# A change to a kernel

A Trainium2 kernel in raw Bass. Each change is traced through the code before it is run; then its result is given, and at the end why.

## The inputs

From the reference program:

~~~python
D_MODEL = 1024
BATCH = 1
SEQ = 256
DEPTH = 1
CHUNK = 64
EPS = 1e-6
GLA_HEADS = 4
GLA_DK = 128
GLA_DV = 128
GLA_LOWRANK = 16
GLA_TAU = 16.0
GLA_QK = GLA_HEADS * GLA_DK
GLA_V = GLA_HEADS * GLA_DV
SGU_GROUPS = 4
SGU_GROUP_DIM = 128
SGU_BLOCK = 128
SGU_W = SGU_GROUPS * SGU_GROUP_DIM
PEER_HEADS = 8
PEER_DKEY = 256
PEER_NKEYS = 128
PEER_TOPK = 16
PEER_EXPERTS = PEER_NKEYS * PEER_NKEYS
PEER_TOKEN_BLOCK = 128
IN_COLS = (GLA_QK, GLA_QK, GLA_V, GLA_V, GLA_LOWRANK, SGU_W, SGU_W, D_MODEL, D_MODEL)
IN_WIDTH = sum(IN_COLS)
ATTN_HEADS = 8
ATTN_QK_DIM = 32
ATTN_V_DIM = 2 * ATTN_QK_DIM
ATTN_WIDTH = ATTN_HEADS * ATTN_V_DIM
Q_BLOCK = 128
SSM_HEADS = 16
SSM_HEAD_DIM = 64
SSM_WIDTH = SSM_HEADS * SSM_HEAD_DIM
SSM_GROUPS = 2
SSM_HEADS_PER_GROUP = SSM_HEADS // SSM_GROUPS
SSM_STATE = 128
CONV_WIDTH = 4
CHUNK_2 = 128
MIX_WIDTH = ATTN_WIDTH + SSM_WIDTH
D_FF = 2816
Q_COLS = ATTN_HEADS * 2 * ATTN_QK_DIM
K_COLS = ATTN_HEADS * 2 * ATTN_QK_DIM
def setup_inputs(seed=0):
    out = dict(first_inputs(seed))
    for name, value in second_inputs(seed + 1).items():
        if name != "x":
            out[name + "_2"] = value
    return out
def setup_inputs(seed=0):
    import zlib
    import numpy as np
    out = dict(_drawn_inputs(seed))
    spreads = {}
    factors = {'gla_norm_g': 7.925,
     'sgu_ln_g': 11.824,
     'sgu_ln_b': 11.82,
     'sgu_b': 8.311,
     'lambda_q1_2': 8.0,
     'lambda_k1_2': 6.248,
     'lambda_k2_2': 45.925,
     'attn_subln_g_2': 3.068,
     'conv_b_2': 3.429,
     'ffn2_post_g_2': 3.571,
     'norm2_g': 2.829}
    for name, (base, spread) in spreads.items():
        noise = np.random.default_rng([zlib.crc32(name.encode()), seed]).standard_normal(out[name].shape)
        drawn = base * np.exp(spread * noise) if base else spread * noise
        out[name] = __import__('jax').numpy.asarray(drawn.astype(out[name].dtype))
    for name, factor in factors.items():
        out[name] = (out[name] * factor).astype(out[name].dtype)
    return out
~~~

## The kernel

This version passes the check below. Parts that the changes do not touch are left out, as marked.

~~~python
import math
from contextlib import ExitStack
import concourse.bass as bass
from concourse import mybir
P = 128
T, D = 256, 1024
NT, NK = T // P, D // P
RING = 3
PART = 1024
ITEM = 2 * PART
NBUF = 3
EPS = 1e-6
# ... lines 13 to 15 left out
SPARSE = 96
# ... lines 17 to 24 left out
PICKS = SPARSE
# ... lines 26 to 46 left out
S_WA, S_WB, S_WO, S_WQ, S_EXP = (4 * n for n in (10, 11, 12, 14, 18))
S_FFA = S_EXP
S_MIX = S_FFA + 3 * NF
# ... lines 50 to 124 left out
assert _parts == S_FFA
# ... lines 126 to 160 left out
PART_BUF = [p % NBUF for p in range(S_END)]
# ... lines 162 to 166 left out
T_PART = {"n1": -3, "ya": S_WA - 9, "yb": S_WA, "mg": S_WO - 1, "n2": S_WQ - 1, "idx": S_EXP - 1, "ext": S_EXP - 1,
          "ffa": S_FFA - 2, "mix": S_MIX - 2, "dtt": S_MIX + 1, "xs": S_AK - 1, "bm": S_AK - 1, "pt": S_ZZ + 4, "att": S_WM - 1,
# ... lines 169 to 200 left out
def program(nc, x, panels1, experts, peer_u, peer_v, ffa, panels2, ffb, cols, conv_cols, w_low, w_gate_up, w_sgu, k12,
# ... lines 202 to 210 left out
    with ctx:
# ... lines 212 to 217 left out
        whi = sb("whi", [P, NBUF, PART], f32r)
        wlo = sb("wlo", [P, NBUF, PART], f32r)
        hi_plain = nc.alloc_sbuf_tensor_at("hi_plain", [P, NBUF, PART], f32, offset=weights_at)
        lo_plain = nc.alloc_sbuf_tensor_at("lo_plain", [P, NBUF, PART], f32, offset=weights_at + 4 * NBUF * PART)
# ... lines 222 to 304 left out
        HS, AS = cut(PICKS), cut(PICKS)
        ROWS = cut(PICKS).bitcast(u32)
        GATES = Cut(TAIL_AT)(PICKS)
# ... lines 308 to 351 left out
        GATHERED = [t[:, b, :] for t in (hi_plain, lo_plain) for b in range(NBUF)]
        slot_ready = [sem(f"slot_ready{s}") for s in range(RING)]
        part_hi, part_lo, part_used = sem("part_hi"), sem("part_lo"), sem("part_used")
# ... lines 355 to 360 left out
        main_done = sem("main_done")
# ... lines 362 to 376 left out
        row_used, row_gelu, dots_done = sem("row_used"), sem("row_gelu"), sem("dots_done")
# ... lines 378 to 443 left out
        def round_part(act, p):
            wait_loaded(act, item_of(p))
            if p >= NBUF:
# ... lines 447 to 460 left out
        def _(sp):
# ... lines 462 to 497 left out
            stream(FFA0, FFI, ffa, S_FFA)
# ... lines 499 to 506 left out
        def _(pool):
# ... lines 508 to 537 left out
            for n in range(2 * PICKS):
                if n >= BUFS:
                    pool.wait_ge(row_used, n - BUFS + 1)
                pool.indirect_dma_start(
                    out=GATHERED[n % BUFS], out_offset=None, in_=(peer_u, peer_v)[n // PICKS][:, :],
                    in_offset=bass.IndirectOffsetOnAxis(ap=ROWS[:, n % PICKS:n % PICKS + 1], axis=0))\
# ... lines 544 to 562 left out
        def _(pe):
# ... lines 564 to 869 left out
            pe.wait_ge(row_used, 2 * PICKS)
# ... lines 871 to 947 left out
            feed_forward(S_FFA, 0, [f"fa{i}" for i in range(4)], between=lambda: (turn_back(2), turn_back(3)))
# ... lines 949 to 1069 left out
        def _(act):
            steps = [0]
            parts = [0]
            def split_to(p):
                for q in range(parts[0], p + 1):
                    round_part(act, q)
                parts[0] = max(parts[0], p + 1)
# ... lines 1077 to 1130 left out
            def warm_root(i):
                act.activation(warm[i], ident[:, 0:1], ACT.Sqrt)
# ... lines 1133 to 1155 left out
            warm_root(0)
# ... lines 1157 to 1199 left out
            warm_root(4)
            tiles = [X[:, tt, :] for tt in range(NT)]
            squares = XN.rearrange("p t d -> p (t d)")
            for hf in range(2):
                for tt in range(NT):
                    n = 2 * tt + hf
                    if hf:
                        split_to(S_WQ + tt)
                    read_out(act, f"ho{2 * hf + tt}")
                    act.activation(squares[:, 512 * n:512 * n + 512], X[:, tt, 512 * hf:512 * hf + 512], ACT.Square,
                                   accum_out=nst[:, 1, n:n + 1]).then_inc(norm_sq, 1)
                    if hf:
                        tile_root(1, tt, 3 + tt)
            stream_hi("n2")
            act.dma_start(XROWS[:, 0, :], row_post[4:5, :].broadcast_to([P, D])).then_inc(row_in, 16)
            for k in range(NK):
                if k % 2 == 0:
                    t_read_wait(act, T_AT["n2"] + k // 2)
                last = act.activation(XF[:, k, :], t_bank("n2", k // 2)[:, T * (k % 2) + SPARSE:T * (k % 2) + T], ACT.Copy,
                                      scale=col("norm2", k))
            last.then_inc(xf_ready, 1)
            for h in range(PEER_H + 1):
                if h < PEER_H:
                    b = take(f"wq{h}")
                    read_done(act.activation(QP[:, 2 * h:2 * h + 2, :], b.rearrange("p (c t) -> p c t", c=2),
                                             ACT.Copy))
                if h:
                    b = take(f"sc{h - 1}")
                    read_done(act.activation(SC[:, :, 2 * h - 2:2 * h, :].rearrange("p t a k -> p a t k"),
                                             b.rearrange("p (a t k) -> p a t k", a=2, t=NT), ACT.Copy))
            def early_gelu(n):
                act.wait_ge(h_done, n + 1)
                act.activation(G[:, n, :], ps[:, EARLY_BANK[n % 4], 0:TD], ACT.Gelu_apprx_tanh).then_inc(gelu_done, 1)
            for n in range(FIRST):
                early_gelu(n)
                if n == FIRST // 5:
                    act.wait_ge(xrow_ready, 1)
                    act.wait_ge(rows_ready, 1)
                    for m in (1, 2):
                        act.activation(XROWS[0:SPARSE, m, :], XROWS[0:SPARSE, 0, :], ACT.Copy)
                    for m in range(3):
                        last = act.activation(XROWS[SPARSE:P, m, :], XROWS[32 * m:32 * m + 32, 0, :], ACT.Copy)
                    last.then_inc(xrows_ready, 1)
                if n == FIRST - 5:
                    act.wait_ge(top_shift, 1)
                    act.activation(GS, GS, ACT.Exp).then_inc(top_exp, 1)
            turned_pair("idx", 1)
            act.activation(gT, t_bank("idx", 1)[:, 0:T], ACT.Copy).then_inc(t_read[1], 1)
            t_read_wait(act, T_AT["idx"] + 1)
            def gate_scale(g, b):
                act.wait_ge(hot_ready, g + 1)
                for j in range(ONES):
                    t = SPARSE + g * ONES + j
                    last = act.activation(ONE2[:, b, j, :], ONE2[:, b, j, :], ACT.Copy, scale=gT[:, t:t + 1])
                last.then_inc(one_scaled, 1)
            def gate_copy(g, b):
                act.wait_ge(gate_mm, g + 1)
                src = ps[:, 4 + 2 * b:6 + 2 * b, :].rearrange("p k (j c) -> p c (k j)", j=4)
                act.activation(G[:, FIRST + BESIDE:, ONES * g:ONES * g + ONES], src[:, FIRST + BESIDE:], ACT.Copy)\
                   .then_inc(gate_out, 1)
            def beside_gelu(n):
                act.wait_ge(h_done, FIRST + n + 1)
                act.activation(ps[:, beside_bank(n), 0:TD], ps[:, beside_bank(n), 0:TD], ACT.Gelu_apprx_tanh).then_inc(gelu_done, 1)
            gate_scale(0, 0)
            for g in range(GROUPS):
                beside_gelu(3 * g)
                beside_gelu(3 * g + 1)
                if g + 1 < GROUPS:
                    gate_scale(g + 1, (g + 1) % 2)
                beside_gelu(3 * g + 2)
                gate_copy(g, g % 2)
            for n in range(BESIDE, BESIDE + LATE):
                beside_gelu(n)
            act.activation(SEL[0:SPARSE], ident[0:SPARSE, 0:SPARSE], ACT.Copy)
            act.activation(SEL[SPARSE:P], ident[64:SPARSE, 0:SPARSE], ACT.Copy).then_inc(sel_made, 1)
            for i in range(PICKS // 32):
                act.wait_ge(dots_done, i + 1)
                c = slice(32 * i, 32 * i + 32)
                act.activation(HS[:, c], HS[:, c], ACT.Gelu_apprx_tanh).then_inc(row_gelu, 1)
            act.wait_ge(row_used, PICKS + 65)
# ... lines 1280 to 1288 stand in the diff
                   .then_inc(turned_first, 1)
            stream_hi("ffa", range(2))
            for j in range(2, 4):
                act.wait_ge(turned_second, j - 1)
                stream_hi("ffa", [j])
            def back(j):
# ... lines 1295 to 1300 stand in the diff
            norm_roots(3)
            def mixing_loads():
                act.dma_start(PG, row_post[1:2, :].broadcast_to([P, D])).then_inc(post_in, 16)
                act.dma_start(WD, w_dt).then_inc(mix_in, 16)
                act.dma_start(CONV, conv_cols).then_inc(mix_in, 16)
                act.dma_start(SMALL, row_small.rearrange("(o a) n -> o a n", o=1).broadcast_to([P, 3, SSM_H]))\
                   .then_inc(mix_in, 16)
                act.dma_start(LAM, row_lam.rearrange("(o a) n -> o a n", o=1).broadcast_to([P, 4, AT_D]))\
                   .then_inc(mix_in, 16)
            def feed_forward(s0, base):
                def silu(f, b):
                    act.wait_ge(gate_sum, f + (base + 1))
                    act.activation(HID[:, b, :], HID[:, b, :], ACT.Silu).then_inc(silu_done, 1)
                used = NF - 1 if base else 0
                counted = FFB_COUNT if base else FFA_COUNT
                split_to(s0 + 4)
                silu(0, 0)
                split_to(s0 + 7)
                silu(1, 1)
                if base:
                    act.dma_start(PG, row_post[3:4, :].broadcast_to([P, D])).then_inc(post_in, 16)
                else:
                    mixing_loads()
                with act.Fori(1, NF // 2 - 2, 1) as i:
                    for s in range(2):
                        f, p = i * 2 + s, s0 + 2 + 3 * s
                        for j in range(3):
                            q = p + j
                            wait_loaded(act, item_of(q), i * 16)
                            if j == 0:
                                act.wait_ge(part_used, f + (counted + 1))
                            elif j == 1:
                                act.wait_ge(gu_done, f + (base + 1))
                            else:
                                act.wait_ge(fa_used, f + used)
                            act.activation(whi[:, buf(q), :], half(item_of(q), q % 2), ACT.Copy)\
                               .then_inc(part_hi, 1)
                        silu(f, s)
                parts[0] = s0 + 3 * NF - 10
                split_to(s0 + 3 * NF - 9)
                silu(NF - 4, 0)
                split_to(s0 + 3 * NF - 7)
                silu(NF - 3, 1)
                split_to(s0 + 3 * NF - 4)
                silu(NF - 2, 0)
                split_to(s0 + 3 * NF - 2)
                silu(NF - 1, 1)
                split_to(s0 + 3 * NF - 1)
                if not base:
                    split_to(S_MIX)
            feed_forward(S_FFA, 0)
            products_of = lambda name: ([bank(f"{name}{i}") for i in range(4)],
                                        [lambda i=i: arrived(act, f"{name}{i}") for i in range(4)])
            warm_root(2)
            tile_stats(4, *products_of("fa"))
            split_to(S_MIX + 1)
            stream_hi("mix")
            norm_stats(5, tiles, [lambda: act.wait_ge(x_half, 2), lambda: act.wait_ge(x_new, 4)])
            act.dma_start(PG, row_post[2:3, :].broadcast_to([P, D])).then_inc(post_in, 16)
            def conv_first(j):
                split_to(S_XB + 2 * j + 4)
                read_out(act, f"xb{j}")
                for c in range(2 * j, 2 * j + 2):
                    last = act.activation(XBC[:, c, :], XRAW[:, c, CONVW - 1:], ACT.Identity,
                                          scale=CONV[:, c, CONVW - 1:CONVW], bias=CONV[:, c, CONVW:CONVW + 1])
                last.then_inc(conv_begun, 1)
            def conv_act(j):
                act.wait_ge(conv_out, j + 1)
                act.activation(XBC[:, 2 * j:2 * j + 2, :], XBC[:, 2 * j:2 * j + 2, :], ACT.Silu).then_inc(conv_silu, 1)
            def to_tokens(j):
                turned_pair("xs", j)
                b = t_bank("xs", j).rearrange("p (k t n) -> p t k n", k=2, t=NT)
                dst = XS[:, :, T * j:T * j + T].rearrange("p t (k n) -> p t k n", k=2)
                act.activation(dst, b, ACT.Copy).then_inc(t_read[(T_AT["xs"] + j) % 2], 1)
            conv_first(0)
            act.wait_ge(dt_abs, 1)
            link(act.activation(DU, DU, ACT.Exp, scale=-1.0))
            act.activation(SMALL[:, 1, :], SMALL[:, 1, :], ACT.Exp)
            act.wait_ge(lam_sum, 1)
            act.activation(LS[:, 2:4], LS[:, 0:2], ACT.Exp).then_inc(lam_exp, 1)
# ... lines 1381 to 1429 left out
            warm_root(3)
# ... lines 1431 to 1445 left out
            warm_root(0)
# ... lines 1447 to 1459 left out
            warm_root(1)
# ... lines 1461 to 1465 left out
        def _(dve):
            steps = [0]
            parts = [0]
            def split_to(p):
                for q in range(parts[0], p + 1):
                    if not pooled(q):
                        rest_part(dve, q)
                parts[0] = max(parts[0], p + 1)
# ... lines 1474 to 1726 left out
            def dots_to(n):
                n = min(n, PICKS)
                for k in range(dots[0], n):
# ... lines 1730 to 1732 left out
                    dve.tensor_tensor_reduce(u, u, XROWS[:, k // 32, :], 1.0, 0.0, ALU.mult, ALU.add, HS[:, k:k + 1])\
                       .then_inc(row_used, 1)
                    if k % 32 == 31:
                        dve.wait_ge(row_used, k + 1)
                        dve.sem_inc(dots_done, 1)
                dots[0] = n
            def row_sum(k):
                v = gathered(PICKS + k)
# ... lines 1741 to 1743 left out
                if k:
                    dve.wait_ge(row_used, PICKS + k)
# ... lines 1746 to 1752 left out
                ins.then_inc(row_used, 1)
# ... lines 1754 to 1787 left out
            first, second, own = I1S[:, 0, :], I2S[:, 0, :], slice(0, SPARSE)
            dve.scalar_tensor_tensor(ROWS[own], first[own, own], float(NKEYS), second[own, own], ALU.mult, ALU.add)
            for m in range(3):
                part = slice(32 * m, 32 * m + 32)
                ins = dve.scalar_tensor_tensor(ROWS[SPARSE:P, part], first[part, SPARSE:P], float(NKEYS), second[part, SPARSE:P],
                                               ALU.mult, ALU.add)
            ins.then_inc(rows_ready, 1)
            for i in range(PEER_H // 2):
                top_heads(i, 1)
                dots_to(6 * i + 6)
            best = BEST.rearrange("p t (h k) -> p (t h) k", h=PEER_H)
            gs = GS.rearrange("p t (h k) -> p (t h) k", h=PEER_H)
            dve.tensor_tensor(gs, best, best[:, :, 0:1].broadcast_to([P, NT * PEER_H, TOPK]), ALU.subtract)\
               .then_inc(top_shift, 1)
            picks(1)
            dots_to(28)
            dve.wait_ge(top_exp, 1)
            pst = PST.rearrange("p t h -> p (t h)")
            link(dve.tensor_reduce(pst, gs, AX, ALU.add))
            link(dve.reciprocal(pst, pst))
            dve.tensor_tensor(gs, gs, pst.unsqueeze(2).broadcast_to([P, NT * PEER_H, TOPK]), ALU.mult)\
               .then_inc(sel_ready, 1)
            dve.wait_ge(sel_ready, 1)
            gates = GS[:, 0, :]
            dve.tensor_copy(GATES[own], gates[own, own])
            for m in range(3):
                part = slice(32 * m, 32 * m + 32)
                dve.tensor_copy(GATES[SPARSE:P, part], gates[part, SPARSE:P])
            turned_pair("idx", 0)
            dve.tensor_copy(i1T, t_bank("idx", 0)[:, 0:T])
            link(dve.tensor_copy(i2T, t_bank("idx", 0)[:, T:2 * T]))
            dve.sem_inc(t_read[0], 1)
            t_read_wait(dve, T_AT["idx"] + 1)
            def gate_times(g, b):
                dve.wait_ge(gate_out, g + 1)
                src = ps[:, 4 + 2 * b:6 + 2 * b, :].rearrange("p k (j c) -> p c (k j)", j=4)[:, 0:FIRST + BESIDE]
                gates = G[:, 0:FIRST + BESIDE, ONES * g:ONES * g + ONES]
                dve.tensor_tensor(gates, gates, src, ALU.mult).then_inc(gate_mul, 1)
            def beside_times(n):
                dve.wait_ge(gelu_done, FIRST + n + 1)
                slot = G[:, FIRST + n, :]
                dve.tensor_tensor(slot, slot, ps[:, beside_bank(n), 0:TD], ALU.mult).then_inc(beside_done, 1)
            def hots(out, idx, g, n):
                shape = [P, n, P]
                t = SPARSE + g * ONES
                return dve.tensor_tensor(out, IOTA.unsqueeze(1).broadcast_to(shape),
                                         idx[:, t:t + n].unsqueeze(2).broadcast_to(shape), ALU.is_equal)
            def one_hots(g, b):
                if g >= 2:
                    dve.wait_ge(gate_mm, g - 1)
                hots(ONE2[:, b], i2T, g, ONES).then_inc(hot_ready, 1)
                hots(ONE1[b], i1T, g, ONES).then_inc(one_ready, 1)
            dve.wait_ge(pool_const, 1)
            dve.wait_ge(beside_ones, 1)
            dve.wait_ge(main_done, MAIN_AT["wq7"] + 1)
            one_hots(0, 0)
            for g in range(GROUPS):
                if g + 1 < GROUPS:
                    one_hots(g + 1, (g + 1) % 2)
                if g:
                    dve.wait_ge(gate_mul, g)
                for n in range(3 * g, 3 * g + 3):
                    beside_times(n)
                dots_to(28 + 3 * g + 3)
                dve.wait_ge(beside_done, 3 * g + 3)
                gate_times(g, g % 2)
            dve.wait_ge(gate_mul, GROUPS)
            for n in range(BESIDE, BESIDE + LATE):
                dve.wait_ge(gate_out, GROUPS)
                beside_times(n)
                dots_to(28 + 3 * GROUPS + 2 * (n - BESIDE + 1) // 3)
            for i in range(PICKS // 32):
                dots_to(max(dots[0], 32 * i + 32))
                dve.wait_ge(row_gelu, i + 1)
                c = slice(32 * i, 32 * i + 32)
                ins = dve.tensor_tensor(AS[:, c], HS[:, c], GATES[:, c], ALU.mult)
            link(ins)
            for k in range(PICKS):
                row_sum(k)
                if k == 80:
# ... lines 1868 to 1874 stand in the diff
                   .then_inc(turned_second, 1)
            stream_lo("ffa")
            dve.wait_ge(final_in, 16)
            for tt in range(NT):
                dve.wait_ge(t_done, T_AT["ext"] + 2 * tt + 2)
                dve.wait_ge(norm_sq, sum(NORM_PARTS[:2]) + tt + 1)
                b = T_BANK[T_AT["ext"] + 2 * tt]
                dve.tensor_tensor(XN2[:, tt, :], ps[:, b:b + 2, :].rearrange("p a c -> p (a c)"), FG, ALU.mult)\
                   .then_inc(yf_ready, 1)
            dve.wait_ge(yf_ready, NT)
            dve.sem_inc(t_read[0], 4)
            dve.sem_inc(x_new, 1)
            def first_scales():
                norm_root(2)
                mean, first, second = nst[:, 1, 4:6], nst[:, 0, 8:10], nst[:, 1, 8:10]
                link(dve.tensor_tensor(mean, first, first, ALU.mult))
                dve.wait_ge(norm_sq, sum(NORM_PARTS[:4]))
                dve.tensor_tensor(mean, mean, nst[:, 1, 0:2], ALU.mult).then_inc(norm_ms, 1)
                norm_root(3)
                dve.tensor_tensor(second, second, first, ALU.mult).then_inc(rs_ready, 1)
            def feed_forward(s0, base):
                used = NF - 1 if base else 0
                def hidden_step(f, n):
                    dve.wait_ge(dve_hidden, f * 5 + (5 * base + n))
                def gate_reduce(f, b):
                    dve.wait_ge(gu_done, f + (base + 1))
                    dve.tensor_reduce(HID[:, b, :], ps[:, 6 - 2 * b].rearrange("p (a t) -> p t a", a=2), AX, ALU.add)\
                       .then_inc(dve_hidden, 1)
                def gate_scale(f, b, scales=RSB, reduced=1):
                    hidden_step(f, reduced)
                    dve.tensor_tensor(HID[:, b, :], HID[:, b, :], scales, ALU.mult).then_inc(gate_sum, 1)
                def gate_add(f, b):
                    gate_reduce(f, b)
                    gate_scale(f, b)
                def up_reduce(f, b, wait_used=True):
                    if wait_used or f or base:
                        dve.wait_ge(fa_ready, f + base)
                    dve.tensor_reduce(HAf, ps[:, 7 - 2 * b].rearrange("p (a t) -> p t a", a=2), AX, ALU.add)\
                       .then_inc(dve_hidden, 1)
                def up_product(f, b):
                    hidden_step(f, 2)
                    dve.tensor_tensor(HAf, HAf, RSB, ALU.mult).then_inc(dve_hidden, 1)
                    hidden_step(f, 3)
                    dve.wait_ge(silu_done, f + (base + 1))
                    dve.tensor_tensor(HAf, HID[:, b, :], HAf, ALU.mult).then_inc(dve_hidden, 1)
                def up_parts(f, b, wait_used=True, copied=5):
                    hidden_step(f, 4)
                    if wait_used:
                        dve.wait_ge(fa_used, f + (used - 1))
                    dve.tensor_copy(HAh[:, b, :], HAf).then_inc(dve_hidden, 1)
                    hidden_step(f, copied)
                    dve.tensor_tensor(HAl[:, b, :], HAf, HAh[:, b, :].bitcast(f32), ALU.subtract)\
                       .then_inc(fa_ready, 1)
                def up_scale(f, b, wait_used=True):
                    up_product(f, b)
                    up_parts(f, b, wait_used)
                def times_up(f, b, wait_used=True):
                    up_reduce(f, b, wait_used)
                    up_scale(f, b, wait_used)
                def last_times_up(f, b):
                    up_reduce(f, b)
                    up_product(f, b)
                    split_to(s0 + 3 * NF - 1)
                    hidden_step(f, 4)
                    dve.wait_ge(fa_used, f + (used - 1))
                    first, second = slice(0, P), slice(P, T)
                    link(dve.tensor_copy(HAh[:, b, first], HAf[:, first]))
                    dve.tensor_tensor(HAl[:, b, first], HAf[:, first], HAh[:, b, first].bitcast(f32), ALU.subtract)\
                       .then_inc(fa_first, 1)
                    dve.tensor_copy(HAh[:, b, second], HAf[:, second]).then_inc(dve_hidden, 1)
                    hidden_step(f, 5)
                    dve.tensor_tensor(HAl[:, b, second], HAf[:, second], HAh[:, b, second].bitcast(f32), ALU.subtract)\
                       .then_inc(fa_ready, 1)
                split_to(s0 + 2)
                if base:
                    norm_root(7)
                    dve.sem_inc(rs_ready, 1)
                    split_to(s0 + 3)
                gate_reduce(0, 0)
                up_reduce(0, 0, wait_used=False)
# ... lines 1955 to 2004 left out
            feed_forward(S_FFA, 0)
# ... lines 2006 to 2260 left out
~~~

## The check

Each version is built for the chip and then run in the instruction-level simulator with its race detector on. The run must end, and the outputs must be finite and agree with the reference within bounds. A version can fail by a data race, a semaphore race, a deadlock, NaN or inf, wrong values, a read of memory that it has not written, or a refusal by the build. The simulator fills memory that was never written with NaN and refuses most reads of bytes that still belong to an earlier tile. The race detector takes semaphore waits and drains, with what follows from them, as order. Queue order serves between TensorE's matmuls and transposes, except in the row-tile case below; on another engine it does not order a compute instruction's write after an earlier compute instruction's read, whatever the distance. It also counts as data races, when nothing orders them, two engines on one PSUM bank and 32-partition quadrant, reads included; two matmuls from different row tiles of one tiling mode into one bank and quadrant; and two Pool instructions in which different Q7 cores both read or both write the same 16 partitions, the cores being counted from each operand's start partition. A wait on an engine's compute instruction covers its earlier compute instructions. Most reads of SBUF or PSUM bytes last written under another tensor's name are refused, padding included.

## Change 1, to the kernel above

~~~diff
--- before.py
+++ after.py
@@ -1280,9 +1280,10 @@
             for m in range(2):
                 last = act.activation(XROWS[32 * m:32 * m + 32, 0, :], XROWS[SPARSE:P, m, :], ACT.Copy)
             last.then_inc(tails_moved, 1)
+            warm_root(1)
+            act.wait_ge(row_used, 2 * PICKS - NBUF)
+            split_to(S_FFA + 1)
             act.wait_ge(row_used, 2 * PICKS)
-            split_to(S_FFA + 2)
-            warm_root(1)
             for j in range(2):
                 turned_pair("ffa", j)
                 act.activation(OT[:, 2 * j:2 * j + 2, :], t_bank("ffa", j).rearrange("p (k t) -> p k t", k=2), ACT.Copy)\
@@ -1295,6 +1296,7 @@
                 return ps[:, T_BANK[T_AT["ext"] + 2 * j]:T_BANK[T_AT["ext"] + 2 * j] + 2, :].rearrange("p a c -> p (a c)")
             norm_squares(2, [back(tt) for tt in range(NT)],
                          [lambda tt=tt: act.wait_ge(t_done, T_AT["ext"] + 2 * tt + 2) for tt in range(NT)])
+            split_to(S_FFA + 2)
             norm_squares(3, [XN2[:, tt, :] for tt in range(NT)], [lambda: act.wait_ge(yf_ready, 1), lambda: act.wait_ge(yf_ready, 2)])
             norm_roots(2)
             split_to(S_FFA + 3)
@@ -1868,7 +1870,7 @@
                     dve.wait_ge(tails_moved, 1)
                     dve.wait_ge(row_used, PICKS + k + 1)
                     link(dve.tensor_tensor(XROWS[0:64, 2, :], XROWS[0:64, 2, :], XROWS[0:64, 0, :], ALU.add))
-            split_to(S_FFA + 2)
+            split_to(S_FFA + 1)
             for j in range(2, 4):
                 turned_pair("ffa", j)
                 dve.tensor_copy(OT[:, 2 * j:2 * j + 2, :], t_bank("ffa", j).rearrange("p (k t) -> p k t", k=2))\
~~~

### Trace

1. Hunks in order.
 - ACT, before the "ffa" turns: `warm_root(1)` moves first, a wait `row_used >= 2 * PICKS - NBUF` is added, and `split_to` stops at `S_FFA + 1` and runs before the full `row_used` wait. Touches `whi`, `part_hi`, `warm[1]`.
 - ACT: `split_to(S_FFA + 2)` is added between `norm_squares(2)` and `norm_squares(3)`.
 - DVE: `split_to(S_FFA + 2)` becomes `S_FFA + 1`. Touches `wlo`, `part_lo`. Part `S_FFA + 2` falls to the printed `split_to(s0 + 2)` in `feed_forward`.

2. Numbers. `S_EXP = 4 * 18 = 72`, so `S_FFA = 72`. With `PART_BUF = p % 3`, parts 72, 73, 74 take buffers 0, 1, 2. `GATHERED` lists hi 0, 1, 2, then lo 0, 1, 2, so six buffers. Gather n uses n % 6: 186, 187, 188 are hi 0, 1, 2, and 189, 190, 191 are lo 0, 1, 2. The new threshold is 192 - 3 = 189.

3. Can ACT overwrite a `hi_plain` row that DVE still reads? The last users of hi 0 and hi 1 are rows 186 and 187. Each row adds one to `row_used`: `dots_to` gives 96, `row_sum(k)` gives one each. Value 189 means rows 0 to 188 are complete, and `if k: dve.wait_ge(row_used, PICKS + k)` keeps the increments in order. ACT writes `whi` 0 and 1 only after it. The gathers into those buffers landed before DVE consumed them, and no later gather names a hi buffer (n ends at 191). Closed by the threshold 189. `whi` 2 is written only after `act.wait_ge(row_used, 2 * PICKS)`.

4. DVE writes `wlo`, where rows 189 to 191 sat. Previously `part_hi` followed ACT's wait for 192, which carried the order; now it carries only 189. Is DVE's own write after its own read left unordered? Queue order does not count here. For k = 95, the last `row_sum` waits `row_used >= 96 + 95 = 191`, so rows 189 (lo 0) and 190 (lo 1) are complete before anything later on DVE. Parts 72 and 73 write exactly lo 0 and lo 1. Row 191 (lo 2) is not covered by that wait, and lo 2 belongs to part 74.

5. Part 74 on DVE now comes in `feed_forward`, after `turned_pair("ffa", j)` and after waits on `t_done` up to `T_AT["ext"] + 4`. PE has `pe.wait_ge(row_used, 2 * PICKS)` ahead of its `feed_forward`, whose `between` performs `turn_back(2)` and `turn_back(3)`. The `t_done` wait for the last turn therefore carries row 191's completion. ACT's `part_hi` for 74 also follows its wait for 192. Two edges cover lo 2. Keeping the old DVE bound would have asked for part 74 before ACT gets to it; the third hunk avoids that.

6. Another writer of `wlo`: DVE skips `pooled(q)` parts. If part 72 or 73 were pooled, Pool could write lo 0 or lo 1 after `part_hi` while row 189 or 190 is being read. The definition of `pooled` and Pool's lines after the gathers are left out, including any wait there. No printed line shows 72 or 73 pooled, so this remains an open risk and not a finding.

7. Deadlock through part 74? ACT's `norm_squares(2)` waits `t_done` to `ext + 4`, hence `turn_back(2)` and `turn_back(3)`. If PE needed part 74 before `between`, ACT would never produce it. Part roles follow from the loop: part 3f+3 waits `gu_done` f+1, and 3f+4 waits `fa_used`; so 72 and 73 are the gate and up of f = 0, 74 and 75 those of f = 1, and 76 the first down part. In the earlier code part 75 already came after `norm_squares(2)` on ACT, so `between` precedes the end of step 1. Its natural point is in or right after step 0, needing 72 and 73 at most. The exact point inside PE's `feed_forward` is left out.

8. DVE against ACT in that stretch: DVE's `yf_ready` work waits `norm_sq` up to `sum(NORM_PARTS[:2]) + 2`, which `norm_squares(2)` supplies before ACT reaches part 74. ACT's part 74 needs its loaded item and the old use of part 71. `norm_squares(3)` waits `yf_ready`, which DVE gives without part 74's lo half. No cycle.

9. DVE's progress to 189 and 192: its k = 80 wait on `tails_moved` is met by ACT before the new wait. ACT's new split holds up none of the remaining `row_sum` calls.

10. `warm_root(1)` writes `warm[1]` from `ident[:, 0:1]`, both existing operands with the same form as other calls. Order of root warming relative to Copy changes no value. Part 74 still receives hi then lo, with the same `part_hi` order 72, 73, 74.

11. Weighing: the riskiest new access is DVE writing `wlo` 0 and 1 after `part_hi` that promises only 189. It closes on `dve.wait_ge(row_used, PICKS + k)` at k = 95, with lo 2 held back for the later edge. What remains is pooling of early parts and the place of `between`, both unseen. A pass is forecast.

Verdict before the run: it passes the check (chance of passing: 80 in 100).

### Result

The version passed the check. It also gave the right result on a Trainium2 chip.

## Why change 1 passed

A near version failed with a data race:

~~~text
RaceCondition: Single-core race (core 0)
WRITE(whi) without proper synchronization with prior op READ(hi_plain_49) which is DVE instruction #954, but this WRITE is only synchronized with DVE instructions through #927.
[cut]
~~~

From that version to this one:

~~~diff
--- before.py
+++ after.py
@@ -1282,4 +1282,5 @@
             last.then_inc(tails_moved, 1)
             warm_root(1)
+            act.wait_ge(row_used, 2 * PICKS - NBUF)
             split_to(S_FFA + 1)
             act.wait_ge(row_used, 2 * PICKS)
~~~

The most fragile point is ACT writing `whi` while DVE still reads rows gathered under `hi_plain`. `GATHERED` lists three hi buffers, then three lo. With six buffers in rotation, gathers 186, 187 and 188 are the last in hi 0, 1 and 2, and 189 to 191 go to lo. Each row adds one to `row_used`, so `act.wait_ge(row_used, 2 * PICKS - NBUF)`, which is 192 - 3 = 189, covers rows 0 to 188. Parts 72 and 73 then write hi 0 and hi 1 safely.

The near version lacks only that line. Its last printed ACT wait on DVE's rows before `split_to(S_FFA + 1)` is `act.wait_ge(row_used, PICKS + 65)`, 161. The message says the WRITE(whi) is ordered with DVE only through #927, while #954 still reads `hi_plain_49`. That read is likely a late `row_sum` of the last gathers in hi 0 or hi 1; the message gives no row.

On the lo side, the last `row_sum` waits for 96 + 95 = 191, so rows 189 and 190 are complete before DVE writes lo 0 and lo 1 in `split_to(S_FFA + 1)`. The rule, waits and drains and not queue distance give order between compute instructions off TensorE, comes from the check's text; the buffer map comes from the code.

The trace in hindsight. The forecast was right. Step 3 decided it: threshold 189, hi rows ending at 188. Step 4 adds the lo side, 191 at k = 95. 

The near version's message confirms the question in step 3: without the wait at 189 the `whi` write races. Step 6 rested on the unseen `pooled` and Pool's lines; the pass settles for the simulator that no race arises there, without showing whether 72 or 73 are pooled. Step 7 rested on the unseen place of `between` in PE's `feed_forward`; the completed run settles that no deadlock follows. Step 5 also leans on the left-out `rest_part` for its `part_hi` edge, and its remark that the old DVE bound would ask for part 74 too early is not run.

To carry over. When a write into memory shared under two names is moved ahead of a full completion wait, map the last users of each buffer and check that the smaller threshold covers them. Check separately the sibling buffers that another engine writes and that had inherited their order from the full wait.
